# A change to a kernel

A Trainium2 kernel in Tile for eight cores. Each change is traced through the code before it is run; then its result is given, and at the end why.

## The inputs

From the reference program:

~~~python
D_MODEL = 1024
BATCH = 1
SEQ = 512
DEPTH = 2
HEAD_DIM = 64
D_MIX = D_MODEL
DIFF_WIDTH = D_MIX // 2
DIFF_HEADS = DIFF_WIDTH // (2 * HEAD_DIM)
SWA_WIDTH = D_MIX - DIFF_WIDTH
SWA_HEADS = SWA_WIDTH // HEAD_DIM
SWA_KV_HEADS = 2
SWA_GROUP = SWA_HEADS // SWA_KV_HEADS
WINDOW = 128
BLOCK = 128
ROPE_THETA = 10000.0
D_FF = -(-8 * D_MODEL // (3 * 256)) * 256
EPS = 1e-6
NEG = -1e30
DQ_DIFF = DIFF_HEADS * 2 * HEAD_DIM
DK_DIFF = DIFF_HEADS * 2 * HEAD_DIM
DV_DIFF = DIFF_HEADS * 2 * HEAD_DIM
DQ_SWA = SWA_HEADS * HEAD_DIM
DK_SWA = SWA_KV_HEADS * HEAD_DIM
DV_SWA = SWA_KV_HEADS * HEAD_DIM
SPLITS = tuple(np.cumsum([DQ_DIFF, DK_DIFF, DV_DIFF, DQ_SWA, DK_SWA])[:].tolist())
D_IN_PROJ = DQ_DIFF + DK_DIFF + DV_DIFF + DQ_SWA + DK_SWA + DV_SWA
kernel_name = "hymba_diffattn_swa_sink_sandwich_adaln"
_drawn_inputs = setup_float32
def setup_float32(seed: int = 0) -> dict:
    key = jax.random.key(0)
    ks = jax.random.split(key, 20)
    f32 = jnp.float32
    nrm = lambda k, shape, s: jax.random.normal(k, shape, f32) * s
    gain = lambda k, shape: 1.0 + 0.02 * jax.random.normal(k, shape, f32)
    return {
        "x": nrm(ks[0], (BATCH, SEQ, D_MODEL), 1.0),
        "c": nrm(ks[1], (BATCH, D_MODEL), 1.0),
        "ada_w": nrm(ks[2], (DEPTH, D_MODEL, 6 * D_MODEL), 0.5 * D_MODEL ** -0.5),
        "ada_b": nrm(ks[3], (DEPTH, 6 * D_MODEL), 0.02),
        "g_mix_pre": gain(ks[4], (DEPTH, D_MODEL)),
        "g_mix_post": gain(ks[5], (DEPTH, D_MODEL)),
        "g_ffn_pre": gain(ks[6], (DEPTH, D_MODEL)),
        "g_ffn_post": gain(ks[7], (DEPTH, D_MODEL)),
        "w_in": nrm(ks[8], (DEPTH, D_MODEL, D_IN_PROJ), D_MODEL ** -0.5),
        "lambda_q1": nrm(ks[9], (DEPTH, HEAD_DIM), 0.1),
        "lambda_k1": nrm(ks[10], (DEPTH, HEAD_DIM), 0.1),
        "lambda_q2": nrm(ks[11], (DEPTH, HEAD_DIM), 0.1),
        "lambda_k2": nrm(ks[12], (DEPTH, HEAD_DIM), 0.1),
        "subln_g": gain(ks[13], (DEPTH, 2 * HEAD_DIM)),
        "sinks": nrm(ks[14], (DEPTH, SWA_HEADS), 0.5),
        "w_out": nrm(ks[15], (DEPTH, D_MIX, D_MODEL), D_MIX ** -0.5),
        "w_gate": nrm(ks[16], (DEPTH, D_MODEL, D_FF), D_MODEL ** -0.5),
        "w_up": nrm(ks[17], (DEPTH, D_MODEL, D_FF), D_MODEL ** -0.5),
        "w_down": nrm(ks[18], (DEPTH, D_FF, D_MODEL), D_FF ** -0.5),
    }
def setup_float32(seed=0):
    import zlib
    import numpy as np
    out = dict(_drawn_inputs(seed))
    spreads = {}
    factors = {'g_mix_pre': 6.206,
     'g_mix_post': 5.997,
     'g_ffn_pre': 5.162,
     'g_ffn_post': 6.918,
     'lambda_q1': 8.0,
     'lambda_k1': 3.756,
     'lambda_q2': 3.335,
     'lambda_k2': 2.902,
     'subln_g': 6.787,
     'sinks': 8.0}
    for name, (base, spread) in spreads.items():
        noise = np.random.default_rng([zlib.crc32(name.encode()), seed]).standard_normal(out[name].shape)
        drawn = base * np.exp(spread * noise) if base else spread * noise
        out[name] = __import__('jax').numpy.asarray(drawn.astype(out[name].dtype))
    for name, factor in factors.items():
        out[name] = (out[name] * factor).astype(out[name].dtype)
    return out
def setup_inputs():
    return {k: jnp.asarray(v).astype(jnp.bfloat16) for k, v in setup_float32(0).items()}
~~~

## The kernel

This version passes the check below. Parts that the changes do not touch are left out, as marked.

~~~python
import math
import ml_dtypes
import numpy as np
import concourse.bass as bass
import concourse.tile as tile
from concourse import mybir
BF = mybir.dt.bfloat16
F32 = mybir.dt.float32
F16 = mybir.dt.float16
F32R = mybir.dt.float32r
AF = mybir.ActivationFunctionType
ALU = mybir.AluOpType
AX = mybir.AxisListType
ET = mybir.EngineType
ALL = ("core_a", "core_b", "hbm")
GROUPS = [list(range(8))]
L = 2
D = 1024
NEG = 1e30
def input_shard_spec():
    return {
        "c": (None, ALL),
        "ada_w": (None, ALL, None),
        "sinks": (None, ("core_a", "core_b")),
        "w_gate": (None, None, ALL),
        "w_up": (None, None, ALL),
        "w_down": (None, ALL, None),
    }
def _tables():
# ... lines 30 to 54 left out
    p = np.arange(128) % 64
    k = np.arange(128)[None, :]
    for b in range(2):
        q = (32 * (p // 16) + 16 * b + p % 16)[:, None]
        msk[b, :, 0:128] = np.where(k <= q, NEG, 0.0)
        tri = np.where(k > q, NEG, 0.0)
        msk[b, :, 128:256] = tri
        msk[b, :, 640:768] = tri
    return rope.reshape(256, 1536), con.astype(bf), msk.reshape(256, 768).astype(bf)
def weave(main, side, lead=0, m=1, s=1):
    done = object()
    live = [True, True]
    def go(i, g, n):
        for _ in range(n):
            if live[i] and next(g, done) is done:
                live[i] = False
    go(0, main, lead)
    while any(live):
        go(0, main, m)
        go(1, side, s)
def drain(g):
    for _ in g:
        pass
def kernel(tc: tile.TileContext, ins: dict, outs: list) -> None:
    nc = tc.nc
    out = outs[0]
# ... lines 81 to 84 left out
    with (
        tc.sbuf_pool(name="wts", bufs=1) as wp,
        tc.sbuf_pool(name="per", bufs=1) as pp,
        tc.sbuf_pool(name="act", bufs=1) as ap,
        tc.psum_pool(name="ps", bufs=1) as psp,
        tc.manual_schedule(engines={ET.SP}),
    ):
        banks = {"m": 3, "a": 3, "o": 1, "c": 1}
        scratch = {"m": 4, "a": 2, "c": 3, "f": 3}
        def psum(tag, shape=(128, 512), dt=F32):
            return psp.tile(list(shape), dt, name="ps" + tag, tag="ps" + tag, bufs=banks[tag])
        def act(*a, **k):
            return nc.scalar.activation(*a, **k)
        def big(tag, shape, dt=F32):
            return ap.tile(shape, dt, name="big" + tag, tag="big" + tag, bufs=scratch[tag])
        cT = pp.tile([128, 1], BF, name="cT")
        nc.sync.dma_start(out=cT[:], in_=ins["c"][0, :].rearrange("(p o) -> p o", o=1))
        ada = [wp.tile([128, 6144], BF, name=f"ada{l}") for l in range(L)]
        nc.sync.dma_start(out=ada[0][:, 0:2048], in_=ins["ada_w"][0, :, 0:2048])
        con = pp.tile([128, 384], BF, name="con")
        nc.sync.dma_start(out=con[:], in_=con_d[:, :])
        pid_p = nc.gpsimd.partition_id()
        xrow = big("m", [64, 1024], BF)
        for f in range(2):
            nc.gpsimd.dma_start(
                out=xrow[32 * f : 32 * f + 32, :], in_=ins["x"][0, bass.ds(pid_p * 32 + 256 * f, 32), :]
            )
        pid = nc.sync.partition_id()
        rope = [pp.tile([128, 768], F32, name=f"rope{f}") for f in range(2)]
        msk = pp.tile([128, 768], BF, name="msk")
        lamv = pp.tile([128, 4, 2, 64], BF, name="lamv")
        sinkv = pp.tile([128, 2], BF, name="sinkv")
        scr16 = pp.tile([1, 1], F16, name="scr16")
        scr32 = pp.tile([1, 1], F32, name="scr32")
        def gate(src, dt=F16):
            nc.sync.dma_start(out=(scr16 if dt == F16 else scr32)[:], in_=src)
        wk = [wp.tile([128, 8, 256], BF, name=f"wk{l}") for l in range(L)]
        wq = [wp.tile([128, 8, 256], BF, name=f"wq{l}") for l in range(L)]
        wv = [wp.tile([128, 8, 192], BF, name=f"wv{l}") for l in range(L)]
        w_out, wg, wu, wd = [None] * L, [None] * L, [None] * L, [None] * L
        def load_cols(l, dst, c0, n):
            i = pid // 2 if n == 128 else pid // 4
            nc.sync.dma_start(out=dst, in_=ins["w_in"][l, :, bass.ds(i * n + c0, n)].rearrange("(k p) c -> p k c", p=128))
        def load_k(l):
            load_cols(l, wk[l][:, :, 0:128], 512, 128)
            load_cols(l, wk[l][:, :, 128:192], 2048, 64)
        def load_q(l):
            load_cols(l, wq[l][:, :, 0:128], 0, 128)
            load_cols(l, wq[l][:, :, 128:256], 1536, 128)
        def load_v(l):
            load_cols(l, wv[l][:, :, 0:128], 1024, 128)
            load_cols(l, wv[l][:, :, 128:192], 2176, 64)
        def load_rope(f):
            nc.sync.dma_start(out=rope[f][:], in_=rope_d[bass.ds((pid % 2) * 128, 128), 768 * f : 768 * f + 768])
        def load_wout(l):
            t = wp.tile([128, 8, 1024], BF, name=f"wout{l}", tag="wout")
            nc.sync.dma_start(out=t[:], in_=ins["w_out"][l].rearrange("(k p) d -> p k d", p=128))
            w_out[l] = t
        def load_one(l, nm, lst):
            t = wp.tile([128, 8, 352], BF, name=f"{nm}{l}")
            nc.sync.dma_start(out=t[:], in_=ins[nm][l].rearrange("(k p) f -> p k f", p=128))
            lst[l] = t
        def load_wd(l):
            t = wp.tile([128, 3, 1024], BF, name=f"wd{l}")
            nc.sync.dma_start(out=t[:, 0:2, :], in_=ins["w_down"][l, 0:256, :].rearrange("(k p) d -> p k d", p=128))
            nc.sync.dma_start(out=t[0:96, 2, :], in_=ins["w_down"][l, 256:352, :])
            wd[l] = t
        def load_small():
            nc.sync.dma_start(out=msk[:], in_=msk_d[bass.ds((pid % 2) * 128, 128), :])
            for i, nm in enumerate(["lambda_q1", "lambda_k1", "lambda_q2", "lambda_k2"]):
                nc.sync.dma_start(
                    out=lamv[:, i, :, :].rearrange("p l e -> p (l e)"),
                    in_=ins[nm][:, :].rearrange("l e -> (l e)").unsqueeze(0).to_broadcast([128, 128]),
                )
            for i in range(2):
                nc.sync.dma_start(
                    out=sinkv[64 * i : 64 * i + 64, :],
                    in_=ins["sinks"][:, i : i + 1].rearrange("l o -> o l").to_broadcast([64, 2]),
                )
# ... lines 164 to 167 left out
        rowsA = pp.tile([96, 128], BF, name="rowsA")
        nc.sync.dma_start(out=rowsA[:], in_=ins["ada_b"][:, :].rearrange("l (t p) -> (l t) p", p=128))
        rowsB = pp.tile([66, 128], BF, name="rowsB")
# ... lines 171 to 177 left out
        ones_d = pp.tile([128, 128], BF, name="ones_d")
        nc.vector.memset(ones_d[:], 1.0 / 1024)
        ones_e = pp.tile([128, 128], BF, name="ones_e")
        nc.vector.memset(ones_e[:], 1.0 / 128)
        epst = pp.tile([128, 1], F32, name="epst")
        nc.vector.memset(epst[:], 1e-6)
        lv = pp.tile([128, 2], F32, name="lv")
        nc.vector.memset(lv[:], 1.0)
        junk = pp.tile([128, 512], BF, name="junk")
        nc.vector.memset(junk[:], 0.0)
        def warm(n):
            ps = psum("m")
            for _ in range(n):
                nc.tensor.matmul(ps[:], lhsT=ones_d[:], rhs=junk[:], start=True, stop=True, skip_group_check=True)
        warm(7)
        qbs = [[pp.tile([128, 2, 2, 128], dt, name=f"qb{l}_{f}") for f in range(2)] for l, dt in enumerate((F32R, F16))]
        for f in range(2):
            nc.vector.memset(qbs[0][f][:].bitcast(F32), 0.0)
        def sigmoid(dst, src):
            act(dst, src, AF.Exp, scale=-1.0)
            act(dst, dst, AF.Ln, bias=1.0)
            act(dst, dst, AF.Exp, scale=-1.0)
        nc.scalar.preload_act_table_set("natural_log_exp_and_others")
        csig = pp.tile([128, 1], F32, name="csig")
        sigmoid(csig[:], cT[:])
        ca1 = pp.tile([128, 1], F32, name="ca1")
        nc.vector.tensor_tensor(ca1[:], csig[:], cT[:], op=ALU.mult)
        cact = pp.tile([128, 2], BF, name="cact")
        nc.vector.tensor_copy(cact[:, 0:1], ca1[:])
        nc.vector.tensor_tensor(cact[:, 1:2], ca1[:], cact[:, 0:1], op=ALU.subtract)
        class Mods:
            def __init__(self, l, t0, t1):
                self.l, self.t0, self.t1, self.n = l, t0, t1, t1 - t0
            def part(self):
                l, t0, t1, n = self.l, self.t0, self.t1, self.n
                ps = psum("o", (128, n, 2))
                for t in range(t0, t1):
                    nc.tensor.matmul(
                        ps[:, t - t0, :], lhsT=ada[l][:, 128 * t : 128 * t + 128], rhs=cact[:],
                        start=True, stop=True, skip_group_check=True,
                    )
                self.p = pp.tile([128, n], F32, name=f"mpart{l}_{t0}")
                nc.vector.tensor_reduce(self.p[:], ps[:], axis=AX.X, op=ALU.add)
            def alloc(self):
                self.all = pp.tile([128, 8, self.n], F32, name=f"mall{self.l}_{self.t0}")
            def gather(self):
                self.alloc()
                with tc.collective(replica_groups=GROUPS, shared_outs=[self.all[:]], sems=1) as cc:
                    inc = cc.remote_dma_broadcast_einops(
                        self.all[:], self.p[:], remote_sem=cc.sems[0], repeat="R p f -> S p R f"
                    )
                    cc.wait_inc(cc.sems[0], inc, acquire=[self.all[:]])
            def total(self):
                l, t0, t1 = self.l, self.t0, self.t1
                m = pp.tile([128, self.n], F32, name=f"mod{l}_{t0}")
                nc.vector.tensor_reduce(m[:], self.all[:].rearrange("p r n -> p n r"), axis=AX.X, op=ALU.add)
                nc.vector.tensor_tensor(m[:], m[:], bT[:, 48 * l + t0 : 48 * l + t1], op=ALU.add)
                return m
        def stats(sq, ones, n, tag="c"):
            ss = psum(tag, (128, n))
            nchunk = sq.shape[-1] // n
            for k in range(nchunk):
                nc.tensor.matmul(ss[:], lhsT=ones[:], rhs=sq[:, k * n : (k + 1) * n], start=(k == 0), stop=(k == nchunk - 1))
            return ss
        def rsqrt(ss, n):
            ln = ap.tile([128, n], F32, name="ln", tag=f"ln{n}", bufs=3)
            act(ln[:], ss[:], AF.Ln, bias=epst[:])
            rs = ap.tile([128, n], F32, name="rs", tag=f"rs{n}", bufs=3)
            act(rs[:], ln[:], AF.Exp, scale=-0.5)
            return rs
        def bc(t, n=32):
            return t.unsqueeze(2).to_broadcast([128, 8, n])
        def bcr(t, n=32):
            return t[:, None, :].to_broadcast([128, 8, n])
        def scale_vec(name, sc, g, plus1):
            t = pp.tile([128, 8], F32, name=name)
            nc.vector.scalar_tensor_tensor(
                t[:], in0=sc, scalar=(1.0 if plus1 else 0.0), in1=g, op0=ALU.add, op1=ALU.mult
            )
            return t
        def gtile(l, f, hl=0):
            return pp.tile([128, 8, 32, 8], F16, name=f"hq{l}{f}{hl}", tag=f"hq{f}{hl}")
# ... lines 260 to 273 left out
        vT = pp.tile([128, 162], F32, name="vT")
# ... lines 275 to 278 left out
        xT = pp.tile([128, 2, 8, 32], F32, name="xT")
        nc.vector.tensor_copy(xT[:].rearrange("p f k r -> p k f r"), psx[:].rearrange("p k (f r) -> p k f r", f=2))
        rs0 = rsqrt(stats(sq, ones_d, 64), 64)
        rotr = pp.tile([128, 128], F32R, name="rotr")
# ... lines 283 to 289 left out
        for f in range(2):
# ... lines 291 to 293 left out
            hi = ap.tile([128, 32, 8], F16, name="h2", bufs=5)
            kr = lambda t: t[:].rearrange("p r k -> p k r")
            nc.scalar.copy(kr(hi), xa[:])
            lo = ap.tile([128, 32, 8], F16, name="h2", bufs=5)
# ... lines 298 to 300 left out
        hin = [[[gtile(0, f, 0), gtile(0, f, 1)] for f in range(2)], [None, None]]
# ... lines 302 to 318 left out
        id16 = pp.tile([128, 128], BF, name="id16")
        nc.vector.tensor_scalar(id16[:], ident, 16.0, None, op0=ALU.mult)
        gsubs = pp.tile([128, 2], F32, name="gsubs")
        nsink = pp.tile([128, 2], F32, name="nsink")
        def small_vectors():
            lprod = big("m", [128, 2, 2, 64])
            nc.vector.tensor_tensor(lprod[:, 0], lamv[:, 0], lamv[:, 1], op=ALU.mult)
            nc.vector.tensor_tensor(lprod[:, 1], lamv[:, 2], lamv[:, 3], op=ALU.mult)
            lsum = pp.tile([128, 4], F32, name="lsum")
            nc.vector.tensor_reduce(lsum[:], lprod[:].rearrange("p a l e -> p (a l) e"), axis=AX.X, op=ALU.add)
            lexp = pp.tile([128, 4], F32, name="lexp")
            act(lexp[:], lsum[:], AF.Exp)
            nc.vector.tensor_tensor(lv[64:128, :], lexp[64:128, 2:4], lexp[64:128, 0:2], op=ALU.subtract)
            nc.vector.tensor_scalar(nsink[:], sinkv[:], -1.0, None, op0=ALU.mult)
            for l in range(L):
                li = 0.8 - 0.6 * math.exp(-0.3 * l)
                nc.vector.tensor_scalar(lv[64:128, l : l + 1], lv[64:128, l : l + 1], -li, None, op0=ALU.add)
                nc.vector.tensor_scalar(gsubs[:, l : l + 1], gsub[l], 1.0 - li, None, op0=ALU.mult)
        m0r, m1 = Mods(0, 16, 48), Mods(1, 0, 48)
        fw = [128, 128, 96]
        kT = [pp.tile([128, 2, 512], dt, name=f"kT{l}") for l, dt in enumerate((F32R, F16))]
        va = [pp.tile([128, 4, 256], F16, name=f"va{l}") for l in range(L)]
        def qkv(l, f):
            hs = hin[l][f]
            RT, MT = (F32R, F32) if l == 0 else (F16, F16)
            rotm = rotr[:] if l == 0 else rot
            rb = lambda a, n: rope[f][:, None, a : a + n].to_broadcast([128, 2, n])
            Kp = psum("m", (128, 2, 256))
            for i, hx in enumerate(hs):
                for u in range(2):
                    for k in range(8):
                        nc.tensor.matmul(
                            Kp[:, u], lhsT=wk[l][:, k, 128 * u : 128 * u + 128],
                            rhs=hx[:].rearrange("p r t k -> p (r t) k")[:, :, k],
                            start=(i == 0 and u == 0 and k == 0), stop=(i == len(hs) - 1 and k == 7), skip_group_check=True)
                    yield
            rk = big("m", [128, 2, 256], RT)
            nc.scalar.copy(rk[:], Kp[:])
            ak = big("m", [128, 2, 256], MT)
            nc.vector.tensor_tensor(ak[:], Kp[:], rb(0, 256), op=ALU.mult)
            Qp = psum("m", (128, 2, 128))
            Rk = None
            for i, hx in enumerate(hs):
                for u in range(2):
                    for k in range(8):
                        nc.tensor.matmul(
                            Qp[:, u].rearrange("p (r t) -> p r t", r=8), lhsT=wq[l][:, k, 128 * u : 128 * u + 128],
                            rhs=hx[:].rearrange("p r (b t) k -> p r b t k", b=2)[:, :, bass.ds(bq_t, 1), :, k],
                            start=(i == 0 and u == 0 and k == 0), stop=(i == len(hs) - 1 and k == 7), skip_group_check=True)
                    if Rk is None:
                        Rk = psum("m", (128, 2, 256))
                        nc.tensor.matmul(Rk[:], lhsT=rotm, rhs=rk[:], start=True, stop=True)
                        bk = big("m", [128, 2, 256], MT)
                        nc.vector.tensor_tensor(bk[:], Rk[:], rb(256, 256), op=ALU.mult)
                        nc.vector.tensor_tensor(kT[l][:, :, 256 * f : 256 * f + 256], ak[:], bk[:], op=ALU.add)
                    yield
            rq = big("m", [128, 2, 128], RT)
            nc.scalar.copy(rq[:], Qp[:])
            aq = big("m", [128, 2, 128], MT)
            nc.vector.tensor_tensor(aq[:], Qp[:], rb(512, 128), op=ALU.mult)
            Vp = psum("m", (128, 2, 192))
            for j in range(2):
                for k in range(8):
                    nc.tensor.matmul(Vp[:, j], lhsT=hs[0][:].rearrange("p r t k -> p (r t) k")[:, 128 * j : 128 * j + 128, k], rhs=wv[l][:, k, :],
                                     start=(j == 0 and k == 0), stop=(k == 7), skip_group_check=True)
                if j == 0:
                    Rq = psum("m", (128, 2, 128))
                    nc.tensor.matmul(Rq[:], lhsT=rotm, rhs=rq[:], start=True, stop=True)
                    bq = big("m", [128, 2, 128], MT)
                    nc.vector.tensor_tensor(bq[:], Rq[:], rb(640, 128), op=ALU.mult)
                    for i in range(2):
                        v = lambda t: t[64 * i : 64 * i + 64].rearrange("p u (j r) -> p u j r", j=2)
                        nc.vector.tensor_tensor(qbs[l][f][64 * i : 64 * i + 64, :, :, 64 * i : 64 * i + 64], v(aq), v(bq), op=ALU.add)
                    yield
            nc.scalar.copy(va[l][:, 2 * f : 2 * f + 2, 0:192], Vp[:])
            nc.scalar.copy(va[l][:, 2 * f : 2 * f + 2, 192:256], Vp[:, :, 128:192])
            yield
        m_swa = msk[:, 0:256]
        m_dif = msk[:, 256:768]
        tsw = {}
        class Unit:
            def __init__(self, l, unit, j, Od, Os):
                self.l, self.unit, self.j = l, unit, j
                self.i0 = 0 if unit == 0 else max(0, j - 1)
                self.nb = j + 1 - self.i0
                self.nk = 128 * self.nb
                self.o = (Od, Os)[unit][:, j % 2, :]
            def scores(self):
                l, u, j = self.l, self.unit, self.j
                self.S = psum("a", (128, self.nk))
                nc.tensor.matmul(self.S[:], lhsT=qbs[l][j // 2][:, u, j % 2, :],
                                 rhs=kT[l][:, u, 128 * self.i0 : 128 * j + 128], start=True, stop=True)
            def maxes(self):
                nk, l = self.nk, self.l
                self.nm = ap.tile([128, 1], F32, name="nm", bufs=8)
                if self.unit == 0:
                    t = big("a", [128, 512])
                    nc.vector.tensor_tensor_reduce(t[:, 0:nk], self.S[:], m_dif[:, 512 - nk : 512], 1.0, 3e38, ALU.add, ALU.min, accum_out=self.nm[:])
                    self.tin, self.ne = t[:, 0:nk], nk
                else:
                    t = tsw[l, self.j]
                    nc.vector.tensor_tensor_reduce(t[:, 256 - nk : 256], self.S[:], m_swa[:, 256 - nk : 256], 1.0, nsink[:, l : l + 1], ALU.add, ALU.min, accum_out=self.nm[:])
                    self.tin, self.ne = t[:, 256 - nk : 257], nk + 1
            def expo(self):
                self.P = ap.tile([128, 513], F16, name="P", bufs=3)
                self.sm = ap.tile([128, 1], F32, name="sm", bufs=8)
                act(self.P[:, 0 : self.ne], self.tin, AF.Exp, bias=self.nm[:], scale=-1.0, accum_out=self.sm[:])
            def recip(self):
                l = self.l
                rc = ap.tile([128, 1], F32, name="rc", bufs=8)
                nc.vector.reciprocal(rc[:], self.sm[:])
                self.dg = ap.tile([128, 128], F16, name="dg", bufs=3)
                if self.unit == 0:
                    nc.vector.tensor_scalar(self.dg[:, 0:64], sel64, rc[:], lv[:, l : l + 1], op0=ALU.mult, op1=ALU.mult)
                else:
                    nc.vector.tensor_scalar(self.dg[:], ident, rc[:], None, op0=ALU.mult)
            def transp(self):
                self.nq = nq = 64 if self.unit == 0 else 128
                self.PT = psum("a", (128, self.nb, nq))
                for b in range(self.nb):
                    nc.tensor.matmul(self.PT[:, b, :], lhsT=self.P[:, 128 * b : 128 * b + 128], rhs=self.dg[:, 0:nq], start=True, stop=True, skip_group_check=True)
            def evac(self):
                pt = ap.tile([128, 256], F16, name="pt", bufs=3)
                self.pt = pt[:, 0 : self.nb * self.nq].rearrange("p (b q) -> p b q", b=self.nb)
                nc.scalar.copy(self.pt, self.PT[:])
            def av(self):
                u = self.unit
                for b in range(self.nb):
                    nc.tensor.matmul(self.o, lhsT=va[self.l][:, self.i0 + b, 128 * u : 128 * u + 128], rhs=self.pt[:, b, :],
                                     start=(b == 0), stop=(b == self.nb - 1), skip_group_check=True)
        oas = {}
        rows = lambda t: t.rearrange("p j (s t) -> p (j s) t", t=16)
        rows4 = lambda t: t.rearrange("p j (s t) -> p j s t", t=16)
        def attn(l, f):
            O = psum("o", (128, 384))
            Od = O[:, 0:128].rearrange("p (j q) -> p j q", j=2)
            Os = O[:, 128:384].rearrange("p (j q) -> p j q", j=2)
            units = [Unit(l, u, 2 * f + j, Od, Os) for u in range(2) for j in range(2)]
            for j in range(2):
                t = pp.tile([128, 257], F32, name=f"tsw{2 * f + j}", tag=f"tsw{2 * f + j}")
                nc.vector.tensor_copy(t[:, 256:257], nsink[:, l : l + 1])
                tsw[l, 2 * f + j] = t
            n = 4
            for i in range(2):
                units[i].scores()
            units[0].maxes()
            units[0].expo()
            yield
            for i in range(n + 1):
                if i + 1 < n:
                    units[i + 1].maxes()
                    units[i + 1].expo()
                if i + 2 < n:
                    units[i + 2].scores()
                if i < n:
                    units[i].recip()
                    units[i].transp()
                    units[i].evac()
                yield
                if i >= 1:
                    units[i - 1].av()
                if i == 2:
                    sqc = ap.tile([128, 128], BF, name="sqc", bufs=2)
                    act(sqc[:], Od.rearrange("p j r -> p (j r)"), AF.Square)
                    tmp = ap.tile([128, 2, 64], F32, name="odg", bufs=2)
                    nc.vector.tensor_scalar(tmp[:], Od, gsubs[:, l : l + 1], None, op0=ALU.mult)
                if i == 3:
                    ss = stats(sqc, ones_e, 128, "a")
                    rs = rsqrt(ss, 128)
                    ost = ap.tile([128, 8, 2, 16], F16, name="ost", bufs=2)
                    nc.vector.tensor_tensor(ost[:, :, 0], rows(tmp[:]), rs[:].rearrange("p (r t) -> p r t", t=16), op=ALU.mult)
            for i in range(2):
                (nc.vector.tensor_copy, nc.scalar.copy)[i](
                    ost[64 * i : 64 * i + 64, :, 1].rearrange("p (j s) t -> p j s t", j=2), rows4(Os[64 * i : 64 * i + 64, :, 64 * i : 64 * i + 64]))
            oa = pp.tile([128, 8, 2, 16], F16, name=f"oa{f}", tag=f"oa{f}")
            with tc.collective(replica_groups=GROUPS, shared_outs=[oa[:]], sems=1) as cc:
                inc = cc.remote_dma_broadcast_einops(
                    oa[:].rearrange("p r u t -> p r (u t)"), ost[:].rearrange("p r u t -> p r (u t)"),
                    remote_sem=cc.sems[0], rearrange="R p S f -> S p R f")
                cc.wait_inc(cc.sems[0], inc, acquire=[oa[:]])
            oas[l, f] = oa
            yield
        def norm_add(x, y, gg, dst=None):
            w = y.shape[-1]
            sq = ap.tile([128, 8 * w], BF, name="sqh", tag=f"sqh{w}", bufs=3)
            act(sq[:], y[:].rearrange("p k r -> p (k r)"), AF.Square)
            t = big("c", [128, 8, w])
            nc.vector.tensor_tensor(t[:], y[:], bc(gg, w), op=ALU.mult)
            yield
            rs = rsqrt(stats(sq, ones_d, w), w)
            nc.vector.tensor_tensor(t[:], t[:], bcr(rs, w), op=ALU.mult)
            if dst is None:
                nc.vector.tensor_tensor(x, x, t[:], op=ALU.add)
            else:
                pairs = lambda a: a.rearrange("p k (q j) -> p k q j", j=2)
                nc.vector.tensor_tensor(dst.rearrange("p k (j q) -> p k q j", j=2), pairs(x), pairs(t[:]), op=ALU.add)
        def norm_mod(x, A, B, dst):
            sq = ap.tile([128, 256], BF, name="sqh", tag="sqh32", bufs=3)
            act(sq[:], x.rearrange("p k r -> p (k r)"), AF.Square)
            t = big("c", [128, 8, 32])
            nc.vector.tensor_tensor(t[:], x, bc(A), op=ALU.mult)
            yield
            rs = rsqrt(stats(sq, ones_d, 32), 32)
            nc.vector.tensor_tensor(t[:], t[:], bcr(rs), op=ALU.mult)
            nc.vector.tensor_tensor(dst, t[:], bc(B), op=ALU.add)
        def gather_h(dst, h2):
            with tc.collective(replica_groups=GROUPS, shared_outs=[dst[:]], sems=1) as cc:
                inc = cc.remote_dma_broadcast_einops(dst[:], h2[:], remote_sem=cc.sems[0], repeat="R p c f -> S p R c f")
                cc.wait_inc(cc.sems[0], inc, acquire=[dst[:]])
        mvec = {}
        has = {}
        def mixer_out(l, f):
            y = psum("c", (128, 8, 32))
            for dt in range(8):
                for kc in range(8):
                    u, t = kc // 4, kc % 4
                    nc.tensor.matmul(y[:, dt, :], lhsT=w_out[l][:, kc, 128 * dt : 128 * dt + 128],
                                     rhs=oas[l, f][:, 2 * t : 2 * t + 2, u],
                                     start=(kc == 0 and dt == 0), stop=(kc == 7), skip_group_check=True)
                if dt == 3:
                    yield
            v = mvec[l]
            yield from norm_add(xT[:, f], y, v["G1"])
            h2 = ap.tile([128, 8, 32], F16, name="h2", bufs=5)
            yield from norm_mod(xT[:, f], v["A2"], v["sh2"], h2[:])
            ha = pp.tile([128, 8, 8, 32], F16, name=f"ha{f}", tag=f"hq{f}0")
            gather_h(ha, h2)
            has[l, f] = ha
            yield
        yas = {}
        pieces = {(0, 0): [(0, 32)], (0, 1): [(0, 32)], (1, 0): [(0, 32)], (1, 1): [(0, 32)]}
        def ffn(l, f, mid=None):
            acts = [None] * 3
            for ft in (2, 0, 1):
                n = fw[ft]
                ps = psum("m", (128, 2, 256))
                for k in range(8):
                    for i, w in enumerate((wg[l], wu[l])):
                        nc.tensor.matmul(ps[0:n, i, :].rearrange("p (r t) -> p r t", r=8), lhsT=w[:, k, 128 * ft : 128 * ft + n],
                                         rhs=has[l, f][:, :, k, :], start=(k == 0 and i == 0), stop=(k == 7), skip_group_check=True)
                    if k == 3:
                        yield
                th = big("f", [128, 256])
                sigmoid(th[0:n], ps[0:n, 0, :])
                a1 = big("f", [128, 256])
                nc.vector.tensor_tensor(a1[0:n], th[0:n], ps[0:n, 0, :], op=ALU.mult)
                a2 = ap.tile([128, 256], F16, name="a2", bufs=6)
                nc.vector.scalar_tensor_tensor(a2[0:n], in0=a1[0:n], scalar=1.0 / 16, in1=ps[0:n, 1, :], op0=ALU.mult, op1=ALU.mult)
                acts[ft] = a2
                yield
            if mid is not None:
                mid()
            yst = ap.tile([128, 8, 8, 32], F16, name=f"yst{f}", tag=f"yst{f}")
            for d in range(4):
                yp = psum("m", (128, 2, 256))
                for ft in (2, 0, 1):
                    for i2 in range(2):
                        dt = 2 * d + i2
                        nc.tensor.matmul(yp[:, i2, :], lhsT=wd[l][0 : fw[ft], ft, 128 * dt : 128 * dt + 128],
                                         rhs=acts[ft][0 : fw[ft], :], start=(ft == 2 and i2 == 0), stop=(ft == 1), skip_group_check=True)
                eng = nc.vector.tensor_copy if d % 2 == 0 else nc.scalar.copy
                eng(yst[:, :, 2 * d : 2 * d + 2, :].rearrange("p s c r -> p c s r"), yp[:].rearrange("p c (s r) -> p c s r", s=8))
                if d < 3:
                    yield
            ya = pp.tile([128, 8, 8, 32], F16, name=f"ya{f}", tag=f"hq{f}1")
            with tc.collective(replica_groups=GROUPS, shared_outs=[ya[:]], sems=1) as cc:
                inc = cc.remote_dma_broadcast_einops(ya[:], yst[:], remote_sem=cc.sems[0], rearrange="R p S c f -> S p R c f")
                cc.wait_inc(cc.sems[0], inc, acquire=[ya[:]])
            yas[l, f] = ya
            yield
        def reduce_y(l, f):
            y = psum("c", (128, 8, 32))
            for r in range(8):
                nc.tensor.matmul(y[:], lhsT=id16[:], rhs=yas[l, f][:, r], start=(r == 0), stop=(r == 7))
            return y
        def ffn_out_a(f):
            y = reduce_y(0, f)
            yield from norm_add(xT[:, f], y, mvec[0]["G2"])
        def ffn_out_b(f):
            h2 = ap.tile([128, 32, 8], F16, name="h2", bufs=5)
            yield from norm_mod(xT[:, f], mvec[1]["A1"], mvec[1]["sh1"], h2[:].rearrange("p r k -> p k r"))
            t = gtile(1, f)
            gather_h(t, h2)
            hin[1][f] = [t]
            yield
        def last(f):
            y = reduce_y(1, f)
            xo = ap.tile([128, 8, 32], BF, name="xo", bufs=2)
            yield from norm_add(xT[:, f], y, mvec[1]["G2"], dst=xo[:])
            yield
            pso = psum("c", (32, 1024), BF)
            for k in range(8):
                nc.tensor.transpose(pso[:, 128 * k : 128 * k + 128], xo[:, k, :], ident)
            orow = big("c", [32, 1024], BF)
            nc.vector.tensor_copy(orow[:, 0:640], pso[:, 0:640])
            nc.scalar.copy(orow[:, 640:1024], pso[:, 640:1024])
            fin = pp.tile([128, 2, 1024], BF, name=f"fin{f}", tag=f"hq{f}1")
            with tc.collective(replica_groups=GROUPS, shared_outs=[fin[:]], sems=1) as cc:
                inc = cc.remote_dma_broadcast_einops(fin[:], orow[:], remote_sem=cc.sems[0], repeat="R (j p) f -> S (R p) j f", sizes=dict(p=16, S=8))
                cc.wait_inc(cc.sems[0], inc, acquire=[fin[:]])
            nc.sync.dma_start(out=out[0, 256 * f : 256 * f + 256, :].rearrange("(q j) d -> q j d", j=2), in_=fin[:])
            yield
        def vectors(l):
            if l == 0:
                t, o = m0r.total(), 0
                mvec[0] = {}
            else:
                t, o = m1.total(), 16
                mvec[1] = dict(sh1=t[:, 0:8], A1=scale_vec("A1_1", t[:, 8:16], gT[0][1], True))
            gt1, sh2, sc2, gt2 = (t[:, o + 8 * i : o + 8 * i + 8] for i in range(4))
            mvec[l].update(
                G1=scale_vec(f"G1_{l}", gt1, gT[1][l], False), A2=scale_vec(f"A2_{l}", sc2, gT[2][l], True),
                sh2=sh2, G2=scale_vec(f"G2_{l}", gt2, gT[3][l], False))
        def chain(*gs):
            for g in gs:
                yield from g
        drain(qkv(0, 0))
        small_vectors()
        drain(attn(0, 0))
        m0r.part()
        m0r.gather()
        vectors(0)
        gate(oas[0, 0][0:1, 0, 0, 0:1])
        load_one(0, "w_gate", wg)
        load_one(0, "w_up", wu)
        load_wd(0)
        drain(mixer_out(0, 0))
        drain(qkv(0, 1))
        drain(attn(0, 1))
        drain(mixer_out(0, 1))
        gate(has[0, 0][0:1, 0, 0, 0:1])
        nc.sync.dma_start(out=ada[1][:], in_=ins["ada_w"][1])
        drain(ffn(0, 0))
        drain(ffn_out_a(0))
        gate(yas[0, 0][0:1, 0, 0, 0:1])
        load_k(1)
        load_q(1)
        load_v(1)
        nc.gpsimd.tensor_copy(wk[1][:, :, 192:256], wk[1][:, :, 128:192])
        m1.part()
        m1.gather()
        vectors(1)
        drain(ffn_out_b(0))
        drain(ffn(0, 1))
        drain(ffn_out_a(1))
        drain(ffn_out_b(1))
        gate(yas[0, 1][0:1, 0, 0, 0:1])
        load_wout(1)
        drain(qkv(1, 0))
        drain(attn(1, 0))
        gate(hin[1][1][0][0:1, 0, 0, 0:1])
        load_one(1, "w_gate", wg)
        load_one(1, "w_up", wu)
        load_wd(1)
        drain(mixer_out(1, 0))
        drain(qkv(1, 1))
        drain(attn(1, 1))
        drain(mixer_out(1, 1))
        drain(ffn(1, 0))
        drain(last(0))
        drain(ffn(1, 1))
        drain(last(1))
~~~

## The check

Each version is built for the chip and then run in the instruction-level simulator with its race detector on. The run must end, and the outputs must be finite and agree with the reference within bounds. A version can fail by a data race, a semaphore race, a deadlock, NaN or inf, wrong values, a read of memory that it has not written, or a refusal by the build. The simulator fills memory that was never written with NaN and refuses most reads of bytes that still belong to an earlier tile. Tile gives a tile its slot at its first write; tiles of one tag take their slots in the order in which the code first writes them, while other ready work may be reordered; a deadlock over slots is found when the kernel is built.

## Change 1, to the kernel above

~~~diff
--- before.py
+++ after.py
@@ -61,20 +61,32 @@
         msk[b, :, 128:256] = tri
         msk[b, :, 640:768] = tri
     return rope.reshape(256, 1536), con.astype(bf), msk.reshape(256, 768).astype(bf)
-def weave(main, side, lead=0, m=1, s=1):
-    done = object()
-    live = [True, True]
-    def go(i, g, n):
-        for _ in range(n):
-            if live[i] and next(g, done) is done:
-                live[i] = False
-    go(0, main, lead)
-    while any(live):
-        go(0, main, m)
-        go(1, side, s)
-def drain(g):
-    for _ in g:
-        pass
+def emit(stages):
+    t, done, gens, ready = 0.0, {}, {}, {}
+    todo = list(stages)
+    while todo:
+        best = None
+        for st in todo:
+            name, fn, needs = st
+            if name not in ready:
+                if not all(n in done for n in needs):
+                    continue
+                ready[name] = max([done[n] for n in needs], default=0.0)
+                gens[name] = fn()
+            if ready[name] <= t:
+                best = st
+                break
+        if best is None:
+            t = min(ready[st[0]] for st in todo if st[0] in ready)
+            continue
+        name = best[0]
+        try:
+            pe, lat = next(gens[name])
+            t += pe
+            ready[name] = t + lat
+        except StopIteration:
+            done[name] = ready[name]
+            todo.remove(best)
 def kernel(tc: tile.TileContext, ins: dict, outs: list) -> None:
     nc = tc.nc
     out = outs[0]
@@ -87,7 +99,7 @@
         tc.sbuf_pool(name="per", bufs=1) as pp,
         tc.sbuf_pool(name="act", bufs=1) as ap,
         tc.psum_pool(name="ps", bufs=1) as psp,
-        tc.manual_schedule(engines={ET.SP}),
+        tc.manual_schedule(engines={ET.SP, ET.Activation, ET.PE, ET.DVE, ET.Pool}),
     ):
         banks = {"m": 3, "a": 3, "o": 1, "c": 1}
         scratch = {"m": 4, "a": 2, "c": 3, "f": 3}
@@ -210,7 +222,7 @@
                 self.l, self.t0, self.t1, self.n = l, t0, t1, t1 - t0
             def part(self):
                 l, t0, t1, n = self.l, self.t0, self.t1, self.n
-                ps = psum("o", (128, n, 2))
+                ps = psum("c", (128, n, 2))
                 for t in range(t0, t1):
                     nc.tensor.matmul(
                         ps[:, t - t0, :], lhsT=ada[l][:, 128 * t : 128 * t + 128], rhs=cact[:],
@@ -351,13 +363,15 @@
                             Kp[:, u], lhsT=wk[l][:, k, 128 * u : 128 * u + 128],
                             rhs=hx[:].rearrange("p r t k -> p (r t) k")[:, :, k],
                             start=(i == 0 and u == 0 and k == 0), stop=(i == len(hs) - 1 and k == 7), skip_group_check=True)
-                    yield
+                    if (i, u) != (len(hs) - 1, 1):
+                        yield 1.0, 0
             rk = big("m", [128, 2, 256], RT)
             nc.scalar.copy(rk[:], Kp[:])
             ak = big("m", [128, 2, 256], MT)
             nc.vector.tensor_tensor(ak[:], Kp[:], rb(0, 256), op=ALU.mult)
+            yield 1.0, 0
             Qp = psum("m", (128, 2, 128))
-            Rk = None
+            n = 0
             for i, hx in enumerate(hs):
                 for u in range(2):
                     for k in range(8):
@@ -365,17 +379,20 @@
                             Qp[:, u].rearrange("p (r t) -> p r t", r=8), lhsT=wq[l][:, k, 128 * u : 128 * u + 128],
                             rhs=hx[:].rearrange("p r (b t) k -> p r b t k", b=2)[:, :, bass.ds(bq_t, 1), :, k],
                             start=(i == 0 and u == 0 and k == 0), stop=(i == len(hs) - 1 and k == 7), skip_group_check=True)
-                    if Rk is None:
+                    n += 1
+                    if n == 2:
                         Rk = psum("m", (128, 2, 256))
                         nc.tensor.matmul(Rk[:], lhsT=rotm, rhs=rk[:], start=True, stop=True)
                         bk = big("m", [128, 2, 256], MT)
                         nc.vector.tensor_tensor(bk[:], Rk[:], rb(256, 256), op=ALU.mult)
                         nc.vector.tensor_tensor(kT[l][:, :, 256 * f : 256 * f + 256], ak[:], bk[:], op=ALU.add)
-                    yield
+                    if n < 2 * len(hs):
+                        yield 0.6, 0
             rq = big("m", [128, 2, 128], RT)
             nc.scalar.copy(rq[:], Qp[:])
             aq = big("m", [128, 2, 128], MT)
             nc.vector.tensor_tensor(aq[:], Qp[:], rb(512, 128), op=ALU.mult)
+            yield 0.6, 0
             Vp = psum("m", (128, 2, 192))
             for j in range(2):
                 for k in range(8):
@@ -389,10 +406,10 @@
                     for i in range(2):
                         v = lambda t: t[64 * i : 64 * i + 64].rearrange("p u (j r) -> p u j r", j=2)
                         nc.vector.tensor_tensor(qbs[l][f][64 * i : 64 * i + 64, :, :, 64 * i : 64 * i + 64], v(aq), v(bq), op=ALU.add)
-                    yield
+                    yield 0.9, 0
             nc.scalar.copy(va[l][:, 2 * f : 2 * f + 2, 0:192], Vp[:])
             nc.scalar.copy(va[l][:, 2 * f : 2 * f + 2, 192:256], Vp[:, :, 128:192])
-            yield
+            yield 0.8, 0.8
         m_swa = msk[:, 0:256]
         m_dif = msk[:, 256:768]
         tsw = {}
@@ -463,7 +480,7 @@
                 units[i].scores()
             units[0].maxes()
             units[0].expo()
-            yield
+            yield 0.3, 0.9
             for i in range(n + 1):
                 if i + 1 < n:
                     units[i + 1].maxes()
@@ -474,7 +491,8 @@
                     units[i].recip()
                     units[i].transp()
                     units[i].evac()
-                yield
+                if i < n:
+                    yield 0.3, 0.4
                 if i >= 1:
                     units[i - 1].av()
                 if i == 2:
@@ -487,6 +505,8 @@
                     rs = rsqrt(ss, 128)
                     ost = ap.tile([128, 8, 2, 16], F16, name="ost", bufs=2)
                     nc.vector.tensor_tensor(ost[:, :, 0], rows(tmp[:]), rs[:].rearrange("p (r t) -> p r t", t=16), op=ALU.mult)
+                if 1 <= i < n:
+                    yield 0.2, 0.3
             for i in range(2):
                 (nc.vector.tensor_copy, nc.scalar.copy)[i](
                     ost[64 * i : 64 * i + 64, :, 1].rearrange("p (j s) t -> p j s t", j=2), rows4(Os[64 * i : 64 * i + 64, :, 64 * i : 64 * i + 64]))
@@ -497,14 +517,14 @@
                     remote_sem=cc.sems[0], rearrange="R p S f -> S p R f")
                 cc.wait_inc(cc.sems[0], inc, acquire=[oa[:]])
             oas[l, f] = oa
-            yield
+            yield 0.2, 2.2
         def norm_add(x, y, gg, dst=None):
             w = y.shape[-1]
             sq = ap.tile([128, 8 * w], BF, name="sqh", tag=f"sqh{w}", bufs=3)
             act(sq[:], y[:].rearrange("p k r -> p (k r)"), AF.Square)
             t = big("c", [128, 8, w])
             nc.vector.tensor_tensor(t[:], y[:], bc(gg, w), op=ALU.mult)
-            yield
+            yield 1.0, 0.6
             rs = rsqrt(stats(sq, ones_d, w), w)
             nc.vector.tensor_tensor(t[:], t[:], bcr(rs, w), op=ALU.mult)
             if dst is None:
@@ -517,7 +537,7 @@
             act(sq[:], x.rearrange("p k r -> p (k r)"), AF.Square)
             t = big("c", [128, 8, 32])
             nc.vector.tensor_tensor(t[:], x, bc(A), op=ALU.mult)
-            yield
+            yield 0.25, 2.0
             rs = rsqrt(stats(sq, ones_d, 32), 32)
             nc.vector.tensor_tensor(t[:], t[:], bcr(rs), op=ALU.mult)
             nc.vector.tensor_tensor(dst, t[:], bc(B), op=ALU.add)
@@ -536,7 +556,7 @@
                                      rhs=oas[l, f][:, 2 * t : 2 * t + 2, u],
                                      start=(kc == 0 and dt == 0), stop=(kc == 7), skip_group_check=True)
                 if dt == 3:
-                    yield
+                    yield 1.0, 0
             v = mvec[l]
             yield from norm_add(xT[:, f], y, v["G1"])
             h2 = ap.tile([128, 8, 32], F16, name="h2", bufs=5)
@@ -544,10 +564,10 @@
             ha = pp.tile([128, 8, 8, 32], F16, name=f"ha{f}", tag=f"hq{f}0")
             gather_h(ha, h2)
             has[l, f] = ha
-            yield
+            yield 0.25, 4.2
         yas = {}
         pieces = {(0, 0): [(0, 32)], (0, 1): [(0, 32)], (1, 0): [(0, 32)], (1, 1): [(0, 32)]}
-        def ffn(l, f, mid=None):
+        def ffn(l, f):
             acts = [None] * 3
             for ft in (2, 0, 1):
                 n = fw[ft]
@@ -557,7 +577,7 @@
                         nc.tensor.matmul(ps[0:n, i, :].rearrange("p (r t) -> p r t", r=8), lhsT=w[:, k, 128 * ft : 128 * ft + n],
                                          rhs=has[l, f][:, :, k, :], start=(k == 0 and i == 0), stop=(k == 7), skip_group_check=True)
                     if k == 3:
-                        yield
+                        yield 1.0, 0
                 th = big("f", [128, 256])
                 sigmoid(th[0:n], ps[0:n, 0, :])
                 a1 = big("f", [128, 256])
@@ -565,47 +585,57 @@
                 a2 = ap.tile([128, 256], F16, name="a2", bufs=6)
                 nc.vector.scalar_tensor_tensor(a2[0:n], in0=a1[0:n], scalar=1.0 / 16, in1=ps[0:n, 1, :], op0=ALU.mult, op1=ALU.mult)
                 acts[ft] = a2
-                yield
-            if mid is not None:
-                mid()
+                yield 1.0, 0
             yst = ap.tile([128, 8, 8, 32], F16, name=f"yst{f}", tag=f"yst{f}")
-            for d in range(4):
-                yp = psum("m", (128, 2, 256))
-                for ft in (2, 0, 1):
+            def part(d, yp, fts):
+                for ft in fts:
                     for i2 in range(2):
                         dt = 2 * d + i2
                         nc.tensor.matmul(yp[:, i2, :], lhsT=wd[l][0 : fw[ft], ft, 128 * dt : 128 * dt + 128],
                                          rhs=acts[ft][0 : fw[ft], :], start=(ft == 2 and i2 == 0), stop=(ft == 1), skip_group_check=True)
+            def evac(d, yp):
                 eng = nc.vector.tensor_copy if d % 2 == 0 else nc.scalar.copy
                 eng(yst[:, :, 2 * d : 2 * d + 2, :].rearrange("p s c r -> p c s r"), yp[:].rearrange("p c (s r) -> p c s r", s=8))
-                if d < 3:
-                    yield
+            yps = []
+            for d in range(2):
+                yps.append(psum("m", (128, 2, 256)))
+                part(d, yps[d], (2, 0))
+            yield 1.0, 1.2
+            for d in range(2):
+                part(d, yps[d], (1,))
+                evac(d, yps[d])
+            yield 0.5, 0
+            for d in range(2, 4):
+                yp = psum("m", (128, 2, 256))
+                part(d, yp, (2, 0, 1))
+                evac(d, yp)
+                if d == 2:
+                    yield 0.75, 0
             ya = pp.tile([128, 8, 8, 32], F16, name=f"ya{f}", tag=f"hq{f}1")
             with tc.collective(replica_groups=GROUPS, shared_outs=[ya[:]], sems=1) as cc:
                 inc = cc.remote_dma_broadcast_einops(ya[:], yst[:], remote_sem=cc.sems[0], rearrange="R p S c f -> S p R c f")
                 cc.wait_inc(cc.sems[0], inc, acquire=[ya[:]])
             yas[l, f] = ya
-            yield
+            yield 0.75, 3.2
         def reduce_y(l, f):
             y = psum("c", (128, 8, 32))
             for r in range(8):
                 nc.tensor.matmul(y[:], lhsT=id16[:], rhs=yas[l, f][:, r], start=(r == 0), stop=(r == 7))
             return y
-        def ffn_out_a(f):
+        def ffn_out(f):
             y = reduce_y(0, f)
             yield from norm_add(xT[:, f], y, mvec[0]["G2"])
-        def ffn_out_b(f):
             h2 = ap.tile([128, 32, 8], F16, name="h2", bufs=5)
             yield from norm_mod(xT[:, f], mvec[1]["A1"], mvec[1]["sh1"], h2[:].rearrange("p r k -> p k r"))
             t = gtile(1, f)
             gather_h(t, h2)
             hin[1][f] = [t]
-            yield
+            yield 0.25, 4.2
         def last(f):
             y = reduce_y(1, f)
             xo = ap.tile([128, 8, 32], BF, name="xo", bufs=2)
             yield from norm_add(xT[:, f], y, mvec[1]["G2"], dst=xo[:])
-            yield
+            yield 0.25, 1.8
             pso = psum("c", (32, 1024), BF)
             for k in range(8):
                 nc.tensor.transpose(pso[:, 128 * k : 128 * k + 128], xo[:, k, :], ident)
@@ -617,7 +647,7 @@
                 inc = cc.remote_dma_broadcast_einops(fin[:], orow[:], remote_sem=cc.sems[0], repeat="R (j p) f -> S (R p) j f", sizes=dict(p=16, S=8))
                 cc.wait_inc(cc.sems[0], inc, acquire=[fin[:]])
             nc.sync.dma_start(out=out[0, 256 * f : 256 * f + 256, :].rearrange("(q j) d -> q j d", j=2), in_=fin[:])
-            yield
+            yield 0.5, 0
         def vectors(l):
             if l == 0:
                 t, o = m0r.total(), 0
@@ -629,52 +659,78 @@
             mvec[l].update(
                 G1=scale_vec(f"G1_{l}", gt1, gT[1][l], False), A2=scale_vec(f"A2_{l}", sc2, gT[2][l], True),
                 sh2=sh2, G2=scale_vec(f"G2_{l}", gt2, gT[3][l], False))
-        def chain(*gs):
-            for g in gs:
-                yield from g
-        drain(qkv(0, 0))
-        small_vectors()
-        drain(attn(0, 0))
-        m0r.part()
-        m0r.gather()
-        vectors(0)
-        gate(oas[0, 0][0:1, 0, 0, 0:1])
-        load_one(0, "w_gate", wg)
-        load_one(0, "w_up", wu)
-        load_wd(0)
-        drain(mixer_out(0, 0))
-        drain(qkv(0, 1))
-        drain(attn(0, 1))
-        drain(mixer_out(0, 1))
-        gate(has[0, 0][0:1, 0, 0, 0:1])
-        nc.sync.dma_start(out=ada[1][:], in_=ins["ada_w"][1])
-        drain(ffn(0, 0))
-        drain(ffn_out_a(0))
-        gate(yas[0, 0][0:1, 0, 0, 0:1])
-        load_k(1)
-        load_q(1)
-        load_v(1)
-        nc.gpsimd.tensor_copy(wk[1][:, :, 192:256], wk[1][:, :, 128:192])
-        m1.part()
-        m1.gather()
-        vectors(1)
-        drain(ffn_out_b(0))
-        drain(ffn(0, 1))
-        drain(ffn_out_a(1))
-        drain(ffn_out_b(1))
-        gate(yas[0, 1][0:1, 0, 0, 0:1])
-        load_wout(1)
-        drain(qkv(1, 0))
-        drain(attn(1, 0))
-        gate(hin[1][1][0][0:1, 0, 0, 0:1])
-        load_one(1, "w_gate", wg)
-        load_one(1, "w_up", wu)
-        load_wd(1)
-        drain(mixer_out(1, 0))
-        drain(qkv(1, 1))
-        drain(attn(1, 1))
-        drain(mixer_out(1, 1))
-        drain(ffn(1, 0))
-        drain(last(0))
-        drain(ffn(1, 1))
-        drain(last(1))
+        def mods(l):
+            m = (m0r, m1)[l]
+            m.part()
+            m.gather()
+            yield 1.5, 2.5
+            vectors(l)
+            yield 0, 0.5
+        def loads(*fns):
+            def go():
+                for fn in fns:
+                    fn()
+                yield 0, 0
+            return go
+        def wait(us):
+            def go():
+                yield 0, us
+            return go
+        def load_ffn0():
+            gate(oas[0, 0][0:1, 0, 0, 0:1])
+            load_one(0, "w_gate", wg)
+            load_one(0, "w_up", wu)
+            load_wd(0)
+        def load_ada1():
+            gate(has[0, 0][0:1, 0, 0, 0:1])
+            nc.sync.dma_start(out=ada[1][:], in_=ins["ada_w"][1])
+        def load_in1():
+            gate(yas[0, 0][0:1, 0, 0, 0:1])
+            load_k(1)
+            load_q(1)
+            load_v(1)
+            nc.gpsimd.tensor_copy(wk[1][:, :, 192:256], wk[1][:, :, 128:192])
+        def load_out1():
+            gate(yas[0, 1][0:1, 0, 0, 0:1])
+            load_wout(1)
+        def load_ffn1():
+            gate(hin[1][1][0][0:1, 0, 0, 0:1])
+            load_one(1, "w_gate", wg)
+            load_one(1, "w_up", wu)
+            load_wd(1)
+        def small():
+            small_vectors()
+            yield 0, 0
+        S = lambda fn, *a: lambda: fn(*a)
+        emit([
+            ("ldffn0", loads(load_ffn0), ["attn00"]),
+            ("ldada1", loads(load_ada1), ["mix00"]),
+            ("ldin1", loads(load_in1), ["ffn00"]),
+            ("ldout1", loads(load_out1), ["ffn01"]),
+            ("ldffn1", loads(load_ffn1), ["out1"]),
+            ("w0", wait(12.0), []),
+            ("w1", wait(6.0), ["ldada1"]),
+            ("qkv00", S(qkv, 0, 0), []),
+            ("small", small, ["qkv00"]),
+            ("attn00", S(attn, 0, 0), ["small"]),
+            ("mods0", S(mods, 0), ["w0"]),
+            ("mix00", S(mixer_out, 0, 0), ["attn00", "mods0"]),
+            ("attn01", S(attn, 0, 1), ["qkv01", "attn00"]),
+            ("mix01", S(mixer_out, 0, 1), ["attn01", "mix00"]),
+            ("qkv01", S(qkv, 0, 1), ["qkv00"]),
+            ("ffn00", S(ffn, 0, 0), ["mix00", "qkv01"]),
+            ("mods1", S(mods, 1), ["w1"]),
+            ("out0", S(ffn_out, 0), ["ffn00", "mods1"]),
+            ("ffn01", S(ffn, 0, 1), ["mix01", "ffn00"]),
+            ("out1", S(ffn_out, 1), ["ffn01"]),
+            ("attn10", S(attn, 1, 0), ["qkv10", "attn01"]),
+            ("qkv10", S(qkv, 1, 0), ["out0", "ldin1", "ffn01"]),
+            ("mix10", S(mixer_out, 1, 0), ["attn10"]),
+            ("attn11", S(attn, 1, 1), ["qkv11", "attn10"]),
+            ("mix11", S(mixer_out, 1, 1), ["attn11", "mix10"]),
+            ("qkv11", S(qkv, 1, 1), ["out1", "qkv10"]),
+            ("ffn10", S(ffn, 1, 0), ["mix10", "qkv11"]),
+            ("last0", S(last, 0), ["ffn10"]),
+            ("ffn11", S(ffn, 1, 1), ["mix11", "ffn10"]),
+            ("last1", S(last, 1), ["ffn11"]),
+        ])
~~~

### Trace

1. Hunks in order.
 - `weave`/`drain` become `emit`, which orders stage segments at build time by a modelled clock and list priority.
 - `manual_schedule` now names all five engines.
 - `Mods.part` moves from PSUM tag `o` (1 bank) to `c` (1 bank).
 - `qkv`, `attn`, `norm_add`, `norm_mod`, `mixer_out`, `ffn` yield pairs; `Rk` moves to `n == 2`.
 - `ffn` opens two `yps` banks of tag `m`, split by `part(d, yp, fts)`, and evacuates later.
 - `ffn_out_a/b` merge.
 - The straight tail becomes a dependency list that includes loads, waits, mods and small vectors.

2. What does the manual schedule change? Every engine now issues in code order, so the emission order is one total order. A producer emitted before its consumer cannot form a cycle. The danger is a tile whose first write needs a slot whose release is emitted later. The test is therefore to count open tiles per tag at every yield, plus the peak inside the next segment.

3. `emit` by hand. At t=0, `w0` yields `0, 12.0`, so its ready time is 12. `qkv00` has two `hs` entries: K yields bring t to 3, then 4; the four Q yields reach 6.4; V reaches 7.3, then 8.1 with ready 8.9. Nothing else is ready, so t jumps to 8.9, StopIteration sets `done`, `small` runs, and `attn00` yields `0.3, 0.9`. At t=9.2 `qkv01` starts. `min(ready[...])` always has an entry because every need names a listed stage and the graph has no cycle. Removing from `todo` happens outside its `for`. The Python terminates.

4. Tag `o`, one bank. `O` stays open over the whole of `attn`. Can a second owner appear? `attn01` needs `attn00`, `attn10` needs `attn01`, `attn11` needs `attn10`, and `part` has left the tag. One owner at a time; without that move `mods0` at t=12 could have landed inside an open `O`.

5. Tag `c`, one bank. `reduce_y` writes all of `y`, and `norm_add` reads it twice before its first yield. `stats` opens and closes within a segment, as do `pso` and `part`. The exception is `mixer_out`: `if dt == 3: yield 1.0, 0` leaves `y` half written. Can another `c` user enter there? With lat 0, `ready` equals t exactly, so only a stage earlier in the list precedes it. For `mix00`, the earlier `mods0` is a need and is done. For `mix01`, `mods0` and `mix00` are done, and `mods1`/`out0` come later in the list. For `mix11`, `qkv11` already needed `out1`. For `mix10`, `out1` is earlier and is not among its needs, so this one must be timed.

6. `mix10` against `out1`. Let T0 be `ffn01` done. `out1` precedes `qkv10`; its first segment takes t to T0+1.0, ready T0+1.6. If `out0` is done, `qkv10` runs K u0 to T0+2.0; `out1` runs segment two to 2.25, ready 4.25. `qkv10` reaches 3.25, 3.85, 4.45; `out1` then runs its last `stats` and gather. `qkv10` still owes its last Q evacuation and V, then all of `attn10`, before `mix10` starts. If `out0` is late, `qkv10` starts later still. `out1` has left `c` well before `mix10`, so no slot cycle forms.

7. Tag `m`, three banks. At a `qkv` yield one tile is open (Kp, Qp or Vp); Rk or Rq makes two inside a segment. `ffn` holds one `ps` mid-loop, then both `yps` over `yield 1.0, 1.2`. Could qkv's Qp plus Rk join two `yps`, giving four? `ffn00` needs `qkv01`; `ffn01` needs `ffn00`; `qkv10` needs `ffn01`; `qkv11` needs `qkv10`; `ffn10` needs `qkv11`. No ffn overlaps a qkv, nor another ffn. The peak is two, below three.

8. Tag `a`. Two scores open first; `maxes` closes each; at trip i=0 S2 is open beside PT0, two in all. At i=3 `ss` is read by `rsqrt` in its own segment. Attention is serial, so three banks suffice. `P` has at most two open of three: `expo(i+1)` precedes `transp(i)`. `pt` has at most two of three, since `av(i-1)` follows `evac(i)`.

9. SBUF scratch. `big("c")` keeps one `t` per chain over a yield; live chains are at most a mix beside one or two outs or a last, within three; norm_add's `t` closes before norm_mod's opens. `sqh32` follows the same count. `big("m")`: rk and ak wait, bk is the third, `lprod` may add one to a waiting pair; four exist. `a2`: three per ffn of six.

10. `ffn` accumulation. Each `yp` is [128,2,256] fp32, one 2 KiB bank. `start` falls only on ft 2, i2 0. The Trainium skill states that first_mm clears the whole bank's bits on the written quadrants, so i2 1 overwrites on clear bits; ft 0 and later ft 1 accumulate. The split calls keep `(2, 0)` then `(1,)`, `yps[0]` and `yps[1]` are different banks, and both evacuations follow ft 1. The sums are unchanged.

11. `Rk` at `n == 2`. With two hs, n runs 1 to 4 and Rk appears once at 2; with one hs, n=2 is the last trip and still runs. `rk`, `ak` were written earlier, and `kT` is written before the stage ends.

12. Names and loads. Is `w_out[1]` set before `mix10`, which does not need `ldout1`? `ldout1` needs `ffn01` and heads the list; `qkv10` also needs `ffn01`, so the load is emitted first. `ldffn1` likewise precedes `ffn10` through `out1`, and `ldffn0` precedes `ffn00` through `attn00`. `qkv10` names `ldin1`. `mods1` follows `ldada1`. `hin[1][f]` is set by `out0`/`out1`, needs of `qkv10`/`qkv11`. The single `wout` slot: `mix00` and `mix01` are emitted before `ldout1`.

13. Shared tags `hq{f}0`/`hq{f}1`. `ha` in `mix01` displaces `hin[0][1][0]`, read by `qkv01`, already emitted. `gtile(1, f)` displaces `ha`, read by `ffn(0, f)`, and for f=0 by the gate in `ldada1`, which precedes `mods1` and so `out0`. `ya(1,0)` displaces `ya(0,0)` after `out0` and `ldin1`. All cores emit the same collective order, so no core waits on a send that a peer issues behind an opposite wait.

14. The left-out prelude now also issues in code order and its `Mods` use `c`; those lines cannot be checked. No printed line shows an open `c` tile there across a `part`.

15. Weighing: no certain fault was found. The riskiest new access is the half-written `y` on the single `c` bank at `dt == 3`, closed by lat 0, the list order, and for `mix10` the timing of `out1`. Second is the pair of `yps`, closed by the needs lists. The forecast is a pass, with leftover doubt in the unseen prelude.

Verdict before the run: it passes the check (chance of passing: 82 in 100).

### Result

The version passed the check.

## Why change 1 passed

A near version deadlocked:

~~~text
concourse.bass_interp.DeadlockException: Deadlock detected!
Tile pso_493 (needed by I-494, InstMatmult from kernel.py::227) is waiting for a slot of tag 'pso' (without tag= or offset=, a tile's tag is its name) of pool 'ps' (bufs=1); all of that tag's slots are held by pso_420.
If the tiles on a line above must be live at the same time, raise bufs= for their tag or give some of them another tag.
Core 0, ins I-495, InstMatmult from kernel.py::227 deadlocked waiting for instruction I-494, InstMatmult from kernel.py::227 to start in instruction I-495
[cut]
~~~

From that version to this one:

~~~diff
--- before.py
+++ after.py
@@ -223,5 +223,5 @@
             def part(self):
                 l, t0, t1, n = self.l, self.t0, self.t1, self.n
-                ps = psum("o", (128, n, 2))
+                ps = psum("c", (128, n, 2))
                 for t in range(t0, t1):
                     nc.tensor.matmul(
~~~

`attn` calls `O = psum("o", (128, 384))`; the tile takes its slot at its first write, the first `av`, and keeps it over the later yields until the `Os` copies. `banks` gives tag `o` one bank, and change 1 lists `ET.PE` in `manual_schedule`, so PE issues in the order that `emit` writes.

Run `emit`: `attn00` starts at 8.9, `qkv01` interleaves with it, and t reaches 12.8. `w0` is then retired and `attn00` takes one more segment to t = 13.0 (ready 13.3). `mods0`, ready since 12.0, comes next and emits all of `part()` inside the open `O`.

With `psum("o", (128, n, 2))` that first matmul needs a slot whose holder is released only after later `av` matmuls on PE. The near version's message shows the wait: pso_493, needed by I-494 (InstMatmult, kernel.py::227, the matmul line of `part` in the hunk above), waits on tag `pso`, bufs=1, held by pso_420. The holder pso_420 is the `O` of `attn00`: its first `av` is emitted in the segment just before `part()`, and the printed code writes no other tile of tag `o` between them.

`ps = psum("c", (128, n, 2))` prevents it. `part` opens and closes its `c` tile in one segment. The only `c` tile held over a yield is `mixer_out`'s `y` at `yield 1.0, 0`. Lat 0, the list order and the needs, and for `mix10` the timing of `out1`, let no other `c` user in there.

That tag `pso` has one slot (bufs=1) and that pso_420 holds it is in the message; the single bank and the order are in the code. That a slot is released only after all accesses to its tile is Tile's rule, which the message does not spell out.

On a chip. No chip run of this version is shown, and a pass in the simulator leaves that open.

The trace in hindsight. The forecast was right. Step 4 decided it by naming the move to `c` as what keeps `mods0` out of an open `O`; steps 5 and 6 closed `c`.

False steps:
- Step 4, "mods0 at t=12": `emit` first picks it at 13.0.
- Step 4, "stays open over the whole of `attn`": `O` takes its slot only at its first write, `units[0].av()`, which for `attn00` lies in the segment from 12.8 to 13.0. `mods0` comes right after it, so the conclusion stands.
- Step 6, "still owes its last Q evacuation": with one `hs`, the yields after K at 3.25 are 3.85 and 4.45, and the second follows the `rq` copy. Only V and `attn10` remain, so the conclusion stands.
- Step 9, "may add one to a waiting pair": `small` is emitted at 8.9, before `qkv01`, with no pair waiting.

Step 14 rested on left-out lines; the pass settles that doubt for the simulator. Step 2's reading of `manual_schedule` was a guess, and the near version's message fits it.

To carry over. When a change puts PE in manual order and interleaves stages, check for each tag with bufs=1 that no stage can first write it between another holder's first write and last read in the emitted order.
